# A change to a kernel

A Trainium2 kernel in raw Bass. Each change is traced through the code before it is run; then its result is given, and at the end why.

## The inputs

From the reference program:

~~~python
D_MODEL = 1024
BATCH = 1
SEQ = 128
DEPTH = 2
DEC_BATCH = 1
DEC_SEQ = 256
PAST_LEN = 128
GRID_W = 64
N_MIXERS = 2
N_RWKV_LAYERS = (DEPTH + 1) // 2
N_NA_LAYERS = DEPTH // 2
HEAD_DIM = 64
N_HEADS = D_MODEL // HEAD_DIM
DECAY_LORA = 64
ICLR_LORA = 64
GATE_LORA = 128
WIN_ROWS = 8
WIN_COLS = 16
N_GROUPS = 4
EXPERTS_PER_GROUP = 4
N_EXPERTS = N_GROUPS * EXPERTS_PER_GROUP
TOP_K_IN_GROUP = 2
D_EXPERT = 256
N_MOD = 6
NORM_EPS = 1e-6
GN_EPS = 64e-5
ATTN_BLOCK = 128
kernel_name = 'bidir_rwkv7_natten_hmoe_step'
~~~

The reference program's inputs, by name, type and shape:

~~~text
x_prompt: float32 [1, 128, 1024]
x_sample: float32 [1, 256, 1024]
c: float32 [1, 1024]
state_rwkv: float32 [1, 1, 2, 16, 64, 64]
cache_na_k: float32 [1, 1, 128, 16, 64]
cache_na_v: float32 [1, 1, 128, 16, 64]
c_ctx: float32 [1024]
norm_mix: float32 [2, 1024]
norm_ffn: float32 [2, 1024]
ada_w: float32 [2, 1024, 6144]
ada_b: float32 [2, 6144]
rwkv_mu: float32 [1, 6, 1024]
rwkv_w_r: float32 [1, 1024, 1024]
rwkv_w_k: float32 [1, 1024, 1024]
rwkv_w_v: float32 [1, 1024, 1024]
rwkv_w_o: float32 [1, 1024, 1024]
rwkv_w0: float32 [1, 2, 1024]
rwkv_w1: float32 [1, 2, 1024, 64]
rwkv_w2: float32 [1, 2, 64, 1024]
rwkv_a0: float32 [1, 2, 1024]
rwkv_a1: float32 [1, 2, 1024, 64]
rwkv_a2: float32 [1, 2, 64, 1024]
rwkv_g1: float32 [1, 1024, 128]
rwkv_g2: float32 [1, 128, 1024]
rwkv_k_k: float32 [1, 1024]
rwkv_k_a: float32 [1, 1024]
rwkv_r_k: float32 [1, 16, 64]
rwkv_lnx_g: float32 [1, 1024]
rwkv_lnx_b: float32 [1, 1024]
na_w_qkv: float32 [1, 1024, 3072]
na_w_o: float32 [1, 1024, 1024]
na_rpb: float32 [1, 16, 15, 31]
moe_w_grp: float32 [2, 1024, 4]
moe_b_grp: float32 [2, 4]
moe_w_exp: float32 [2, 1024, 16]
moe_b_exp: float32 [2, 16]
moe_w1: float32 [2, 16, 1024, 256]
moe_w3: float32 [2, 16, 1024, 256]
moe_w2: float32 [2, 16, 256, 1024]
final_norm: float32 [1024]
~~~

## The kernel

This version passes the check below. Parts that the changes do not touch are left out, as marked.

~~~python
from contextlib import ExitStack
import numpy as np
import concourse.bass as bass
from concourse import mybir
F32 = mybir.dt.float32
BF16 = mybir.dt.bfloat16
I32 = mybir.dt.int32
ALU = mybir.AluOpType
ACT = mybir.ActivationFunctionType
AX = mybir.AxisListType
P = 128
D = 1024
DC = D // P
# ... lines 14 to 16 left out
H, HD = 16, 64
NS = 6
PIECE = 2048
# ... lines 20 to 29 left out
LEVELS = (4, 5)
# ... lines 31 to 39 left out
S_Y, S_PF, S_PB, S_AF, S_AB, S_R, S_K, S_V, S_NKK = range(9)
NSLAB = 9
def constants():
    s = np.arange(P)
    same = (s[:, None] // HD) == (s[None, :] // HD)
    out = {
        "c_ident": np.eye(P),
        "c_mean": np.full((P, P), 1.0 / D),
        "c_block": same * 1.0,
    }
    hs = np.zeros((P, DC, H))
    for c in range(DC):
        for p in range(P):
            hs[p, c, 2 * c + p // HD] = 1.0
    out["c_headsum"] = hs.reshape(P, DC * H)
    out["c_headcast"] = np.ascontiguousarray(hs.transpose(2, 1, 0)).reshape(H, DC * P)
    reset = np.ones((P, NT, P + 1))
    reset[:, :, 0] = 0.0
    out["c_reset"] = reset.reshape(P, NT * (P + 1))
    earlier = s[:, None] < s[None, :]
    causal = np.zeros((P, 2, 2, P))
    causal[:, 0, 0], causal[:, 0, 1] = earlier, earlier | np.eye(P, dtype=bool)
    causal[:, 1, 0], causal[:, 1, 1] = earlier.T, earlier.T | np.eye(P, dtype=bool)
    out["c_causal"] = causal.reshape(P, 4 * P)
    level = np.zeros((P, 2, len(LEVELS), HD))
    for i, l in enumerate(LEVELS):
        m = 1 << l
        for d in range(2):
            early = [n for n in range(P) if (n // m) % 2 == d]
            for j, n in enumerate(early):
                for t in range(P):
                    level[t, d, i, j] = float(t // (2 * m) == n // (2 * m) and (t // m) % 2 != d)
    out["c_level"] = level.reshape(P, 2 * len(LEVELS) * HD)
    out["c_lower"] = np.tile(np.tril(np.ones((16, 16)), -1).reshape(1, 256), (P, 1))
    col = np.arange(GRID)
    start = np.clip(col - WIN_C // 2, 0, GRID - WIN_C)[:, None]
    cap = np.where((col[None] >= start) & (col[None] < start + WIN_C), 3e38, -BIG)
    out["c_cap"] = np.concatenate([cap[::-1], cap[::-1]])
    sel = np.zeros((P, 4))
    for g in range(4):
        sel[32 * g + np.arange(4), np.arange(4)] = 1.0
    out["c_sel"] = sel
    fold = np.zeros((P, NG + NE))
    for g in range(4):
        fold[32 * g + np.arange(NG + NE), np.arange(NG + NE)] = 1.0
    out["c_fold"] = fold
    out["c_order"] = np.tile(np.arange(EPG, 0, -1.0), (P, NT)).reshape(P, NT * EPG)
    out["c_count"] = np.concatenate([np.tile(s, (P, 1)), s[:, None] + P * np.arange(2 * NT) + 1,
                                     np.tile(BT * np.arange(1.0, THRESHOLDS + 1), (P, 1)),
                                     np.tile([float(b) for pair in PAIR for b in pair] + [-1.0], (P, 1))], 1)
    return {k: np.ascontiguousarray(v, dtype=np.float32) for k, v in out.items()}
class Kernel:
    def __init__(self, nc, a, ctx):
        self.nc, self.a, self.ctx = nc, a, ctx
        self.taken = 0
        self.arrival = []
        self.used = {}
        self.plan = []
        sb = self.sb
        self.slab = sb("slab", [P, NSLAB, SLAB])
        self.ring = sb("ring", [P, NS, PIECE])
        self.ws = sb("ws", [P, 2 * 4864])
        self.ident = sb("ident", [P, P])
        self.mean = sb("mean", [P, P])
        self.vec = sb("vec", [P, NV])
        self.mod = sb("mod", [P, 96, 2])
        self.silu_c = sb("silu_c", [P, DC, 34])
        self.sel = sb("sel", [P, 4])
        self.eps = sb("eps", [P, 1])
        self.omka = sb("omka", [P, DC])
        self.sgate = sb("sgate", [P, T])
        self.s0t = sb("s0t", [P, 2, DC, HD])
        self.ep0 = sb("ep0", [P, 2, DC, NT])
        self.epe = sb("epe", [P, 2, DC, NT])
        self.headsum = sb("headsum", [P, DC, H])
        self.causal = sb("causal", [P, 2, 2, P], BF16)
        self.level = sb("level", [P, 2, len(LEVELS), HD], BF16)
        self.lower = sb("lower", [P, 256])
        self.ones16 = self.slab[:, S_NKK, 0:88].bitcast(BF16)
        spare = self.slab[:, S_K:S_NKK + 1, DC * T:SLAB].bitcast(I32)
        self.overflow_rows = spare[:, 0, 0:OVER]
        self.block_tokens = spare[:, 1, 0:PAIRS]
        self.block_rows = spare[:, 2, 0:PAIRS]
# ... lines 123 to 128 stand in the diff
    def sb(self, name, shape, dt=F32):
        return self.ctx.enter_context(self.nc.sbuf_tensor(name, shape, dt))
    def sem(self, name):
        self.phase_sems.append(self.nc.alloc_semaphore(name=name))
        return self.phase_sems[-1]
    def block(self):
        def run(body):
            with self.nc.Block() as block:
                body(block)
            self.nc.clear_and_free_semaphores(self.phase_sems)
            self.nc.all_engine_barrier()
            self.phase_sems = []
        return run
    def act3(self, s):
        return self.slab[:, s, 0:DC * T].rearrange("p (c t) -> p c t", c=DC)
    def tok3(self, s):
        return self.slab[:, s, 0:NT * D].rearrange("p (n d) -> p n d", n=NT)
    def p4(self, s):
        return self.slab[:, s, :].rearrange("p (c n t) -> p c n t", c=DC, n=NT)
def cols(w, j):
    return w[:, j * 256:(j + 1) * 256].rearrange("(c p) n -> p c n", p=P)
def add_pieces(k):
    a = k.a
    def whole(src, parts=DC):
        return lambda slot: [(k.ring[:, slot, :].rearrange("p (c n) -> p c n", c=parts), src)]
    def lora_in(slot):
        w = k.ring[:, slot, :].rearrange("p (g c n) -> p g c n", g=2, c=DC)
        return ([(w[:, 0, :, 64 * d:64 * d + 64], a["rwkv_w1"][0, d].rearrange("(c p) n -> p c n", p=P))
                 for d in range(2)]
                + [(w[:, 1, :, 64 * d:64 * d + 64], a["rwkv_a1"][0, d].rearrange("(c p) n -> p c n", p=P))
                   for d in range(2)])
    def gate_in(slot):
        w = k.ring[:, slot, 0:D].rearrange("p (c n) -> p c n", c=DC)
        return [(w, a["rwkv_g1"][0].rearrange("(c p) n -> p c n", p=P))]
    def lora_out(slot):
        return [(k.ring[:, slot, 0:D], a["rwkv_w2"][0].rearrange("d r n -> (d r) n")),
                (k.ring[:, slot, D:2 * D], a["rwkv_a2"][0].rearrange("d r n -> (d r) n"))]
    def gate_out(slot):
# ... lines 167 to 173 stand in the diff
    plan += [lora_out] + [None] * NS + [gate_out] + [whole(cols(a["rwkv_w_o"][0], j)) for j in range(4)] + [None] * 8
    def block_piece(name, layer, b):
        def piece(slot):
            return [(k.ring[:, slot, :], a[name][layer][b].rearrange("(p c) n -> p (c n)", p=P))]
        return piece
    def experts(layer):
        return [block_piece(n, layer, b) for s, pair in enumerate(PAIR) if s != SIDE
                for n in ("moe_w1", "moe_w3", "moe_w2") for b in pair if b < NE]
    plan += experts(0)
    plan += [whole(cols(a["na_w_qkv"][0], j)) for j in range(12)]
    plan += [whole(cols(a["na_w_o"][0], j)) for j in range(4)] + [None] * 2 + experts(1)
    k.plan = plan
    raised = [0] * NS
    for n, piece in enumerate(plan):
        raised[n % NS] += 16 * len(piece(n % NS)) if piece else 0
        k.arrival.append(raised[n % NS])
def load_piece(k, eng, n, first=0):
    if n >= len(k.plan) or k.plan[n] is None:
        return
    slot, before = n % NS, n - NS
    while before >= first and k.plan[before] is None and before not in k.used:
        before -= NS
    if before >= first and before in k.used:
        sem, value = k.used[before]
        eng.wait_ge(sem, value)
    for dst, src in k.plan[n](slot):
        eng.dma_start(dst, src).then_inc(k.ring_in[slot], 16)
def load_side(k, eng, layer, pieces):
    for i in pieces:
        name, e = (("moe_w1", "moe_w3", "moe_w2")[i // 2], PAIR[SIDE][i % 2])
        eng.dma_start(k.side[i], k.a[name][layer][e].rearrange("(p c) n -> p (c n)", p=P)).then_inc(k.side_in, 16)
def take_piece(k, eng, n):
    eng.wait_ge(k.ring_in[n % NS], k.arrival[n])
    return k.ring[:, n % NS, :]
def prefetch(k, eng, first, last):
    for n in range(first + NS, last + NS):
        load_piece(k, eng, n, first)
def piece_cols(w):
    return w.rearrange("p (c n) -> p c n", c=DC)
def load_tokens(k, eng, dst, sem):
    eng.dma_start(dst[:, 0, :], k.a["x_prompt"][0]).then_inc(sem, 16)
    eng.dma_start(dst[:, 1:NT, :], k.a["x_sample"][0].rearrange("(n p) d -> p n d", p=P)).then_inc(sem, 16)
def phase_inputs(k):
    nc, a = k.nc, k.a
    consts_in, vec_in, x_in = k.sem("consts_in"), k.sem("vec_in"), k.sem("x_in")
# ... lines 219 to 225 stand in the diff
    pieces = NS
    rvecs = [("norm_mix", 0, 16), ("norm_ffn", 16, 16), ("final_norm", 32, 8), ("c", 40, 8), ("c_ctx", 48, 8),
             ("rwkv_mu", 56, 48), ("rwkv_k_k", 104, 8), ("rwkv_k_a", 112, 8), ("rwkv_r_k", 120, 8)]
    @k.block()
    def _(block):
        @block.sync
        def _(sp):
            sp.dma_start(k.ident[:], a["c_ident"]).then_inc(consts_in, 16)
            for n, at, m in rvecs[0:5]:
# ... lines 235 to 240 stand in the diff
            for n, at, m in rvecs[5:]:
                act.dma_start(rows[0][at:at + m, :], flat(a[n])).then_inc(vec_in, 16)
            for n, at, m in (("rwkv_w0", 0, 16), ("rwkv_a0", 16, 16), ("rwkv_lnx_g", 32, 8), ("rwkv_lnx_b", 40, 8)):
# ... lines 244 to 254 stand in the diff
            nc.scalar.activation(k.silu_c[:, :, 3:4], c2[:, :, 0:1], ACT.Silu).then_inc(sig_c, 1)
            act.wait_ge(x_t, 4)
            nc.scalar.copy(x3[:, 4:8, :], k.psum[:, 4:8, 0:T]).then_inc(x_half, 1)
        @block.gpsimd
        def _(pool):
# ... lines 260 to 268 stand in the diff
            pe.wait_ge(vec_in, 16 * 14)
            at = 0
            for r in rows:
                n = r.shape[0]
# ... lines 273 to 278 stand in the diff
                    pe.wait_ge(vec_ok, 1)
                for n in range(NT):
                    last = nc.tensor.transpose(k.psum[:, c, n * P:(n + 1) * P], xt[:, n, c * P:(c + 1) * P], k.ident[:])
                last.then_inc(x_t, 1)
        @block.vector
        def _(dve):
            dve.wait_ge(vec_t, 1)
            nc.vector.tensor_copy(k.vec[:], vp).then_inc(vec_ok, 1)
            dve.wait_ge(vec_ok, 1)
            nc.vector.tensor_scalar(k.omka[:], k.vec[:, V_KA:V_KA + 8], -1.0, 1.0, ALU.mult, ALU.add).then_inc(x_half, 1)
            dve.wait_ge(x_t, 8)
            nc.vector.tensor_copy(x3[:, 0:4, :], k.psum[:, 0:4, 0:T]).then_inc(x_half, 1)
def flat(ap):
    names = "abcdef"[:len(ap.shape)]
    s = " ".join(names)
    if len(ap.shape) > 1:
        ap = ap.rearrange(f"{s} -> ({s})")
    return ap.rearrange("(r q) -> r q", q=P)
class Norm:
    ACT_PART, POOL_PART, DVE_PART = (0, 2, 4, 6), (1, 3, 5), (7,)
    SQ = 5000
    def __init__(self, k, name, x_slab, h_slab, tmp_slab, v_gain, mod_at, banks):
        self.k, self.mod_at = k, mod_at
        names = ("squared", "added", "summed", "rooted", "inverted", "spread", "scaled", "gained", "moved")
        (self.squared, self.added, self.summed, self.rooted, self.inverted, self.spread, self.scaled, self.gained, self.moved) = (
            k.sem(f"{name}_{n}") for n in names)
        self.x, self.h, self.tmp = k.act3(x_slab), k.act3(h_slab), k.act3(tmp_slab)
        self.gain = k.vec[:, v_gain:v_gain + DC]
        self.ms, self.rstd = k.psum[:, banks[0], 0:NT], k.psum[:, banks[1], 0:T]
        at = self.SQ
        self.total, self.sq = k.ws[:, at:at + T], [k.ws[:, at + T * (i + 1):at + T * (i + 2)] for i in range(2)]
        at += 3 * T
        self.root, self.inverse = k.ws[:, at:at + NT], k.ws[:, at + 4:at + 4 + NT]
        self.warm = k.ws[:, at + 8:at + 9]
        self.gs = k.ws[:, at + 16:at + 32].rearrange("p (c s) -> p c s", s=2)
    def square(self, act, c):
        dst = self.total if c == 0 else self.sq[c % 2]
        if c >= 3:
            act.wait_ge(self.added, c - 2)
        self.k.nc.scalar.activation(dst, self.x[:, c, :], ACT.Square).then_inc(self.squared, 1)
    def add(self, dve, c):
        dve.wait_ge(self.squared, c + 1)
        if c > 1:
            dve.wait_ge(self.added, c - 1)
        self.k.nc.vector.tensor_tensor(self.total, self.total, self.sq[c % 2], ALU.add).then_inc(self.added, 1)
    def mean_of_total(self, pe, sums=DC - 1):
        pe.wait_ge(self.added, sums)
        for n in range(NT):
            last = self.k.nc.tensor.matmul(self.ms[:, n:n + 1], self.total[:, P * n:P * n + P], self.k.mean[:, 0:1],
                                           start=True, stop=True)
        last.then_inc(self.summed, 1)
    def mean_of(self, c, squares):
        for n in range(NT):
            last = self.k.nc.tensor.matmul(self.ms[:, n:n + 1], squares[:, P * n:P * n + P], self.k.mean[:, 0:1],
                                           start=c == 0 and n == 0, stop=c == DC - 1 and n == NT - 1)
        last.then_inc(self.summed, 1)
    def warm_root(self):
        self.k.nc.scalar.activation(self.warm, self.k.eps[:], ACT.Sqrt).then_inc(self.moved, 1)
    def take_root(self, act, sums):
        act.wait_ge(self.summed, sums)
        self.k.nc.scalar.activation(self.root, self.ms, ACT.Sqrt, bias=self.k.eps[:]).then_inc(self.rooted, 1)
    def invert(self, dve):
        dve.wait_ge(self.rooted, 1)
        self.k.nc.vector.reciprocal(self.inverse, self.root).then_inc(self.inverted, 1)
    def broadcast(self, pe):
        pe.wait_ge(self.inverted, 1)
        for n in range(NT):
            last = self.k.nc.tensor.matmul(self.rstd[:, P * n:P * n + P], self.inverse[:, n:n + 1].to_broadcast([P, P]), self.k.ident[:],
                                           start=True, stop=True)
        last.then_inc(self.spread, 1)
    def scale(self, dve):
        dve.wait_ge(self.spread, 1)
        for c in range(DC):
            self.k.nc.vector.tensor_tensor(self.tmp[:, c, :], self.x[:, c, :], self.rstd, ALU.mult).then_inc(self.scaled, 1)
    def gains(self):
        at = self.mod_at + DC
        self.k.nc.vector.scalar_tensor_tensor(self.gs, self.k.mod[:, at:at + DC, :], 1.0,
                                              self.gain.unsqueeze(2).to_broadcast([P, DC, 2]), ALU.add, ALU.mult).then_inc(self.gained, 1)
    def shift_act(self, act, part):
        act.wait_ge(self.gained, 1)
        for c in part:
            act.wait_ge(self.scaled, c + 1)
            for s, (t0, t1) in enumerate(((0, CTX), (CTX, T))):
                self.k.nc.scalar.activation(self.h[:, c, t0:t1], self.tmp[:, c, t0:t1], ACT.Identity,
                                            bias=self.k.mod[:, self.mod_at + c, s:s + 1], scale=self.gs[:, c, s:s + 1]).then_inc(self.moved, 1)
    def shift_on(self, eng, ops, part):
        eng.wait_ge(self.gained, 1)
        for c in part:
            eng.wait_ge(self.scaled, c + 1)
            for s, (t0, t1) in enumerate(((0, CTX), (CTX, T))):
                ops.tensor_scalar(self.h[:, c, t0:t1], self.tmp[:, c, t0:t1], self.gs[:, c, s:s + 1],
                                  self.k.mod[:, self.mod_at + c, s:s + 1], ALU.mult, ALU.add).then_inc(self.moved, 1)
    def scale_final(self, dve):
        dve.wait_ge(self.spread, 1)
        for c in range(DC):
            self.k.nc.vector.scalar_tensor_tensor(self.h[:, c, :], self.x[:, c, :], self.gain[:, c:c + 1], self.rstd,
                                                  ALU.mult, ALU.mult).then_inc(self.scaled, 1)
def phase_ada(k):
    nc = k.nc
    first = k.taken
    k.taken += DC
    multiplied, copied, turned, added = (k.sem(f"ada_{n}") for n in ("multiplied", "copied", "turned", "added"))
    rows = k.ws[:, 0:512]
    acc = k.psum[:, 1, :].rearrange("p (t g x) -> p g t x", t=4, g=4)[:, :, :, 0:2]
    norm = Norm(k, "mix0", S_Y, S_PF, S_NKK, V_NMIX, 0, (2, 3))
    squares = k.act3(S_AF)
    @k.block()
    def _(block):
# ... lines 387 to 398 stand in the diff
                    norm.broadcast(pe)
            pe.wait_ge(copied, 1)
            for t in range(4):
                last = nc.tensor.transpose(k.psum[:, 1, P * t:P * t + P], rows[:, P * t:P * t + P], k.ident[:])
            last.then_inc(turned, 1)
        @block.sync
        def _(sp):
            prefetch(k, sp, first, first + DC - 2)
        @block.scalar
        def _(act):
            norm.warm_root()
            for g in range(4):
                nc.scalar.activation(squares[:, 2 * g:2 * g + 2, :], norm.x[:, 2 * g:2 * g + 2, :], ACT.Square).then_inc(norm.squared, 1)
            norm.take_root(act, 1)
            act.wait_ge(multiplied, DC)
            nc.scalar.copy(rows, k.psum[:, 0, :]).then_inc(copied, 1)
            norm.shift_act(act, (0, 1, 2))
        @block.gpsimd
        def _(pool):
            norm.shift_on(pool, nc.gpsimd, (3, 4))
        @block.vector
        def _(dve):
            for i, m in enumerate((4, 2)):
                dve.wait_ge(norm.squared, 4) if i == 0 else dve.wait_ge(norm.added, 1)
                nc.vector.tensor_tensor(squares[:, 0:m, :], squares[:, 0:m, :], squares[:, m:2 * m, :], ALU.add).then_inc(norm.added, 1)
            dve.wait_ge(norm.added, 2)
            nc.vector.tensor_tensor(norm.total, squares[:, 0, :], squares[:, 1, :], ALU.add).then_inc(norm.added, 1)
            norm.invert(dve)
            norm.scale(dve)
            dve.wait_ge(turned, 1)
            bias = k.vec[:, V_ADAB:V_ADAB + 16].rearrange("p (g t) -> p g t", g=4)
            nc.vector.tensor_tensor(k.mod[:, 0:16, :].rearrange("p (g t) s -> p g t s", g=4), acc,
                                    bias.unsqueeze(3).to_broadcast([P, 4, 4, 2]), ALU.add).then_inc(added, 1)
            dve.wait_ge(added, 1)
            norm.gains()
            norm.shift_on(dve, nc.vector, (5, 6, 7))
def phase_rwkv_project(k):
    nc = k.nc
    first = k.taken
    k.taken += 14
    mixed = k.sem("mixed")
    proj, read_out = k.sem("proj"), k.sem("proj_read")
    step = k.sem("shift_step")
    h, dx = k.act3(S_PF), k.act3(S_PB)
    mix = [k.act3(S_AF), k.act3(S_AB)]
# ... lines 444 to 449 stand in the diff
    @k.block()
    def _(block):
        @block.vector
        def _(dve):
            n = 0
            for t0, t1_ in ((0, CTX), (CTX, T)):
                nc.vector.tensor_tensor(dx[:, :, t0 + 1:t1_ - 1], h[:, :, t0:t1_ - 2], h[:, :, t0 + 2:t1_], ALU.add).then_inc(step, 1)
                nc.vector.tensor_copy(dx[:, :, t0:t0 + 1], h[:, :, t0 + 1:t0 + 2]).then_inc(step, 1)
                nc.vector.tensor_copy(dx[:, :, t1_ - 1:t1_], h[:, :, t1_ - 2:t1_ - 1]).then_inc(step, 1)
            dve.wait_ge(step, 6)
            for g in range(2):
                nc.vector.scalar_tensor_tensor(dx[:, 4 * g:4 * g + 4, :], dx[:, 4 * g:4 * g + 4, :], 0.5,
                                               h[:, 4 * g:4 * g + 4, :], ALU.mult, ALU.subtract).then_inc(step, 1)
            dve.wait_ge(step, 8)
            for i, mu in enumerate(MIX_ORDER):
                if i >= 2:
                    dve.wait_ge(proj, i - 1 if i < 5 else 11)
                for c in range(DC):
                    nc.vector.scalar_tensor_tensor(mix[i % 2][:, c, :], dx[:, c, :], k.vec[:, V_MU + 8 * mu + c:V_MU + 8 * mu + c + 1],
                                                   h[:, c, :], ALU.mult, ALU.add).then_inc(mixed, 1)
        @block.tensor
        def _(pe):
            for i in range(3):
                if i != 1:
                    piece = take_piece(k, pe, first + i // 2)
                w = piece_cols(piece[:, D * (i % 2):D * (i % 2) + D])
                for c in range(DC):
                    pe.wait_ge(mixed, 8 * i + c + 1)
                    last = nc.tensor.matmul(bank(i)[:, 0:T], w[:, c, :], mix[i % 2][:, c, :], start=c == 0, stop=c == DC - 1)
                last.then_inc(proj, 1)
            k.used[first], k.used[first + 1] = (proj, 2), (proj, 3)
            o = 3
            for i in range(3, 5):
                for j in range(4):
                    n = first + 2 + 4 * (i - 3) + j
                    w = piece_cols(take_piece(k, pe, n))
                    for m in range(2):
                        if o >= 8:
                            pe.wait_ge(read_out, o - 7)
                        for c in range(DC):
                            if j == 0 and m == 0:
                                pe.wait_ge(mixed, 8 * i + c + 1)
                            last = nc.tensor.matmul(bank(o)[:, 0:T], w[:, c, m * P:(m + 1) * P], mix[i % 2][:, c, :],
                                                    start=c == 0, stop=c == DC - 1)
                        last.then_inc(proj, 1)
                        o += 1
                    k.used[n] = (proj, o)
            for j in range(4):
                w = piece_cols(take_piece(k, pe, first + 10 + j))
                for n in range(NT):
                    pe.wait_ge(read_out, o - 7)
                    for c in range(DC):
                        if j == 0 and n == 0:
                            pe.wait_ge(mixed, 40 + c + 1)
                        last = nc.tensor.matmul(bank(o)[:, 0:256], mix[1][:, c, n * P:(n + 1) * P], w[:, c, :],
                                                start=c == 0, stop=c == DC - 1)
                    last.then_inc(proj, 1)
                    o += 1
                k.used[first + 10 + j] = (proj, o)
        @block.sync
        def _(sp):
            for n in range(first + NS - 2, first + NS):
                load_piece(k, sp, n, n)
            prefetch(k, sp, first, first + 14)
# ... lines 514 to 521 stand in the diff
            for d in range(2):
                for i in range(2):
                    act.dma_start(k.a["inverses"][d, i].rearrange("(u n) -> u n", u=4)[:, 0:P * P].rearrange("u (s t) -> s u t", t=P),
                                  zeros.rearrange("p (u t) -> p u t", u=4)).then_inc(zero_out, 16)
            act.wait_ge(proj, 1)
            nc.scalar.activation(t1, bank(0)[:, 0:T], ACT.Tanh).then_inc(read_out, 1)
            act.wait_ge(proj, 2)
            nc.scalar.copy(t2, bank(1)[:, 0:T]).then_inc(read_out, 1)
            act.wait_ge(proj, 3)
            nc.scalar.activation(k.sgate[:], bank(2)[:, 0:T], ACT.Sigmoid).then_inc(read_out, 1)
            o = 3
            for dst in (r3, k3):
                for c in range(DC):
                    act.wait_ge(proj, o + 1)
                    nc.scalar.copy(dst[:, c, :], bank(o)[:, 0:T]).then_inc(read_out, 1)
                    o += 1
            for j in range(4):
                for n in range(NT):
                    act.wait_ge(proj, o + 1)
# ... lines 541 to 546 stand in the diff
    k.taken += 1
    names = ("z_done", "z_read", "consts2_in", "scanned", "kk_scaled", "kk_squared", "kk_summed", "kk_copied", "kk_rooted",
             "kk_floored", "kk_inverse", "cast_done", "nkk_ok", "state_in", "state_turned", "state_ok", "edges_ok", "mid_ok",
             "centred", "edge_zero")
    (z_done, z_read, consts2, scanned, kk_scaled, kk_squared, kk_summed, kk_copied, kk_rooted, kk_floored, kk_inverse,
     cast_done, nkk_ok, state_in, state_turned, state_ok, edges_ok, mid_ok, centred, edge_zero) = (k.sem(n) for n in names)
    t1, t2 = k.ws[:, 0:T], k.ws[:, T:2 * T]
    reset = k.ws[:, 768:768 + NT * (P + 1)]
    cast = k.ws[0:H, 1160:1160 + D].rearrange("h (c p) -> h c p", c=DC)
    norm2, norm, inverse = (k.ws[0:H, 2200 + T * i:2200 + T * i + T] for i in range(3))
    mid = [k.ws[:, 3356 + 24 * d:3356 + 24 * d + 24] for d in range(2)]
    state = k.ws[0:HD, 3410:3410 + 2 * D]
    k3, kk, sq = k.act3(S_K), k.act3(S_NKK), k.act3(S_AF)
    rates = k.p4(S_Y)
    def z_bank(d, c):
        return k.psum[:, 3 * d + c % 3, 0:T]
    @k.block()
    def _(block):
        @block.tensor
        def _(pe):
            w = take_piece(k, pe, first)
            def outer(i, src):
                for d in range(2):
                    rows = slice(HD * d, HD * d + HD)
                    for c in range(DC):
                        o = 16 * i + 8 * d + c
                        if c >= 3:
                            pe.wait_ge(z_read, o - 2)
                        elif i:
                            pe.wait_ge(z_read, 8 * (2 * i + d - 1))
                        nc.tensor.matmul(z_bank(d, c), w[rows, D * i + c * P:D * i + c * P + P], src[rows, :],
                                         start=True, stop=True).then_inc(z_done, 1)
            outer(0, t1)
            pe.wait_ge(consts2, 32)
            for c in range(DC):
                pe.wait_ge(kk_squared, c + 1)
                last = nc.tensor.matmul(k.psum[0:H, 6, 0:T], k.headsum[:, c, :], sq[:, c, :], start=c == 0, stop=c == DC - 1)
            last.then_inc(kk_summed, 1)
            outer(1, t2)
            k.used[first] = (z_done, 32)
            pe.wait_ge(z_read, 32)
            pe.wait_ge(state_in, 16)
            for d in range(2):
                for c in range(DC):
                    last = nc.tensor.transpose(k.psum[:, d, HD * c:HD * c + HD], state[:, D * d + c * P:D * d + c * P + P],
                                               k.ident[0:HD, 0:HD])
            last.then_inc(state_turned, 1)
            pe.wait_ge(kk_inverse, 1)
            for c in range(DC):
                if c >= 4:
                    pe.wait_ge(nkk_ok, c - 3)
                nc.tensor.matmul(k.psum[:, 2 + c % 4, 0:T], cast[:, c, :], inverse, start=True, stop=True).then_inc(cast_done, 1)
        @block.sync
        def _(sp):
            sp.dma_start(reset, k.a["c_reset"]).then_inc(consts2, 16)
            sp.dma_start(k.ws[0:H, 1160:1160 + D], k.a["c_headcast"]).then_inc(consts2, 16)
            sp.dma_start(state.rearrange("i (e h j) -> i e h j", e=2, h=H),
                         k.a["state_rwkv"][0, 0].rearrange("e h i j -> i e h j")).then_inc(state_in, 16)
            for i in range(4):
                load_ada(k, sp, i)
            prefetch(k, sp, first, first + 1)
        @block.scalar
        def _(act):
            act.wait_ge(edge_zero, 1)
            for d in range(2):
                if d == 1:
                    act.wait_ge(scanned, 8)
                for c in range(DC):
                    act.wait_ge(z_done, 8 * d + c + 1)
                    nc.scalar.activation(rates[:, c, :, 1:P + 1], z_bank(d, c).rearrange("p (n t) -> p n t", n=NT),
                                         ACT.Sigmoid, bias=k.vec[:, V_W0 + 8 * d + c:V_W0 + 8 * d + c + 1]).then_inc(z_read, 1)
            for c in range(DC):
                act.wait_ge(kk_scaled, c + 1)
                nc.scalar.activation(sq[:, c, :], kk[:, c, :], ACT.Square).then_inc(kk_squared, 1)
            act.wait_ge(kk_summed, 1)
            for d in range(2):
                dst = k.act3((S_AF, S_AB)[d])
                for c in range(DC):
                    act.wait_ge(z_done, 16 + 8 * d + c + 1)
                    nc.scalar.activation(dst[:, c, :], z_bank(d, c), ACT.Sigmoid,
# ... lines 627 to 635 left out
        def _(dve):
# ... lines 637 to 640 left out
            for d in range(2):
                p = k.slab[:, (S_PF, S_PB)[d], :].rearrange("p (c t) -> p c t", c=DC)
                src = k.slab[:, S_Y, :].rearrange("p (c t) -> p c t", c=DC)
# ... lines 644 to 646 left out
            for d in range(2):
                p = k.slab[:, (S_PF, S_PB)[d], :].rearrange("p (n t) -> p n t", t=P + 1)
# ... lines 649 to 660 left out
            for d, (e, n) in enumerate(((k.ep0, 1), (k.epe, 2))):
                nc.vector.tensor_tensor(k.s0t[:, d, :, :], k.psum[:, d, :].rearrange("p (c i) -> p c i", c=DC),
                                        e[:, d, :, n:n + 1].to_broadcast([P, DC, HD]), ALU.mult).then_inc(state_ok, 1)
# ... lines 664 to 668 left out
def load_ada(k, eng, i):
    n, half = divmod(i, 2)
    layer, j = ADA[n]
    src = k.a["ada_w"][layer].rearrange("(c p) n -> p c n", p=P)[:, 4 * half:4 * half + 4, 512 * j:512 * j + 512]
    eng.dma_start(k.ring[:, ADA_SLOTS[i % 4], :].rearrange("p (c n) -> p c n", c=4), src).then_inc(k.ada_in[i % 4], 16)
def phase_scan(k):
    nc = k.nc
    WORDS = 4864
    k.taken += NS
# ... lines 678 to 688 left out
    LV = len(LEVELS)
# ... lines 690 to 700 left out
    class Dir:
# ... lines 702 to 736 left out
        def halves(self, x, level):
            return x.rearrange("p u (b h m) -> p u b h m", h=2, m=1 << level)
# ... lines 739 to 747 left out
    def _(block):
        @block.tensor
        def _(pe):
# ... lines 751 to 794 left out
            def select(m):
                pe.wait_ge(ada_ok, m + 1)
                for t in range(4):
                    last = nc.tensor.matmul(k.psum[:, 2, 4 * t:4 * t + 4], D2[0].rows[:, P * t:P * t + P], k.sel[:],
# ... lines 799 to 805 left out
            for step, q in ROUNDS:
# ... lines 807 to 824 left out
                for i, l in enumerate(LEVELS):
# ... lines 826 to 933 left out
        def _(act):
# ... lines 935 to 966 left out
            for step, q in ROUNDS:
# ... lines 968 to 980 left out
                for i, l in enumerate(LEVELS):
# ... lines 982 to 1004 left out
        def _(dve):
# ... lines 1006 to 1013 left out
            def scaled_rest(d, q, n, odd, r):
# ... lines 1015 to 1017 left out
                res, key = (k.act3(i)[:, bass.ds(2 * q, 2), toks] for i in (S_R, S_K))
# ... lines 1019 to 1031 left out
            def masked(r, d, i):
# ... lines 1033 to 1036 left out
                for part, cols in ((slice(0, P), b.late), (b.early, b.early)):
                    mask = k.causal[part, d, :, cols].unsqueeze(1).to_broadcast([part.stop - part.start, 4, 2, 64])
# ... lines 1039 to 1048 left out
            for step, q in ROUNDS:
# ... lines 1050 to 1058 left out
                for i, l in enumerate(LEVELS):
                    for d, b in enumerate(D2):
                        dve.wait_ge(t_done[d], LV * r + i + 1)
                        src = k.psum[:, b.bank, 0:256].rearrange("p (u b m) -> p u b m", u=4, m=1 << l)
                        mask = k.level[:, d, i, :].rearrange("p (b m) -> p b m", m=1 << l)
# ... lines 1064 to 1110 left out
        def _(pool):
# ... lines 1112 to 1116 left out
            def solve(r):
# ... lines 1118 to 1133 left out
                lower = k.lower[0:64].rearrange("p (i j) -> p i j", i=16)
                nc.gpsimd.tensor_tensor(solution, small, lower, ALU.mult).then_inc(solved, 1)
                nc.gpsimd.tensor_tensor(solution_t, small.rearrange("p i j -> p j i"), lower.rearrange("p i j -> p j i"),
# ... lines 1137 to 1146 left out
            for step, q in ROUNDS:
                odd = q % 2
                r = 4 * step + q
                for d, b in enumerate(D2):
                    n = TILE[step][d]
                    pool.wait_ge(y_ok[d], 2 * r + 2)
                    nc.gpsimd.tensor_copy(b.v.rearrange("p c e n -> p (c e n)"),
                                          k.tok3(S_V)[:, n, bass.ds(256 * q, 256)]).then_inc(staged[d], 1)
# ... lines 1155 to 1171 left out
        def _(sp):
# ... lines 1173 to 1220 left out
            for n in range(k.taken, k.taken + 4):
# ... lines 1222 to 1228 left out
def phase_rwkv_out(k):
    nc = k.nc
    first = k.taken
    k.taken += 13
# ... lines 1233 to 1244 left out
    af, ab, r3, k3, v3, xt, x = (k.act3(S_AF), k.act3(S_AB), k.act3(S_R), k.act3(S_K), k.tok3(S_V), k.tok3(S_NKK), k.act3(S_AB))
    @k.block()
    def _(block):
        @block.tensor
        def _(pe):
# ... lines 1250 to 1265 left out
            for c in range(DC):
                pe.wait_ge(y_squared, c + 1)
                last = nc.tensor.matmul(k.psum[0:H, 2, 0:T], k.headsum[:, c, :], sq[:, c, :], start=c == 0, stop=c == DC - 1)
# ... lines 1269 to 1280 left out
            g2 = take_piece(k, pe, first)
# ... lines 1282 to 1290 left out
            k.used[first] = (g_done, 8)
            for o in range(DC):
                if o % 2 == 0:
                    w = piece_cols(take_piece(k, pe, first + 1 + o // 2))
# ... lines 1295 to 1303 left out
                k.used[first + 1 + o // 2] = (o_done, o + 1)
# ... lines 1305 to 1308 left out
        def _(sp):
# ... lines 1310 to 1312 left out
            prefetch(k, sp, first - NS + 4, first)
# ... lines 1314 to 1350 left out
        def _(dve):
            nc.vector.tensor_scalar(omka2, k.omka[:], 2.0, None, ALU.mult).then_inc(omka2_ok, 1)
            dve.wait_ge(omka2_ok, 1)
            for c in range(DC):
                dve.wait_ge(mean_done, c + 1)
                nc.vector.scalar_tensor_tensor(y[:, c, :], k.psum[:, c % 2, 0:T], -1.0 / HD, y[:, c, :], ALU.mult, ALU.add).then_inc(less_mean, 1)
# ... lines 1357 to 1369 left out
            nc.vector.tensor_scalar(var, k.psum[0:H, 2, 0:T], 1.0 / HD, GN_EPS, ALU.mult, ALU.add).then_inc(var_eps, 1)
# ... lines 1371 to 1403 left out
def phase_router(k, layer, h_slab):
# ... lines 1405 to 1449 left out
    def _(block):
# ... lines 1451 to 1458 left out
        def _(pe):
# ... lines 1460 to 1480 left out
            for n in range(NT):
                for m in range(n + 1):
                    nc.tensor.matmul(k.psum[:, 7, NE * n:NE * n + NE], k.causal[:, 0, 0, :] if m == n else ones,
# ... lines 1484 to 1589 left out
def phase_moe(k, layer, x_slab, name, v_gain, mod_at):
    nc, a = k.nc, k.a
    first = k.taken
    ringed = [(s, kind, g) for s, pair in enumerate(PAIR) if s != SIDE for kind in range(3) for g, b in enumerate(pair) if b < NE]
    k.taken += len(ringed)
# ... lines 1595 to 1598 left out
    over_in = [k.sem(f"moe{layer}_over_in{i}") for i in range(NS)]
# ... lines 1600 to 1603 left out
    got = [k.tok3(S_K), k.tok3(S_V)]
# ... lines 1605 to 1614 left out
    rows = [k.slab[:, S_R, D * i:D * i + D] for i in range(2)]
    cols_ = [k.slab[:, S_Y, D * i:D * i + D].rearrange("p (c s) -> p c s", c=DC) for i in range(2)]
    ys = [k.slab[:, i, 2 * D:3 * D] for i in (S_Y, S_R)]
# ... lines 1618 to 1627 left out
    def taken(pe, s, kind, g):
        if (s, kind, g) in ringed:
            return take_piece(k, pe, first + ringed.index((s, kind, g)))
        i = side_at(s, kind, g)
        if s == SIDE:
            pe.wait_ge(k.side_in, 16 * NS * (layer + 1))
# ... lines 1634 to 1636 left out
    def spent(s, kind, g, event):
        if (s, kind, g) in ringed:
            k.used[first + ringed.index((s, kind, g))] = event
# ... lines 1640 to 1642 left out
    def _(block):
        @block.tensor
        def _(pe):
# ... lines 1646 to 1654 left out
            def inner(s):
                pe.wait_ge(turn_read, 2 * s + 2)
                for kind in range(2):
                    if kind:
                        pe.wait_ge(*((hid_ok, s) if s else (last_ok, 1)))
                    w = [piece_cols(taken(pe, s, kind, g)) for g in groups(s)]
# ... lines 1661 to 1677 left out
            def outer(s):
                w = [taken(pe, s, 2, g).rearrange("p (f n) -> p f n", f=2) for g in groups(s)]
# ... lines 1680 to 1722 left out
        def _(sp):
            prefetch(k, sp, first, first + len(ringed) - 3)
# ... lines 1725 to 1729 left out
            for n in range(first + len(ringed) - 3, first + len(ringed)):
                load_piece(k, sp, n + NS, first)
# ... lines 1732 to 1848 left out
def phase_qkv(k):
    nc, a = k.nc, k.a
    first = k.taken
    k.taken += 12
# ... lines 1853 to 1857 left out
    h, q3, k3, v3 = k.act3(S_Y), k.act3(S_PF), k.act3(S_PB), k.tok3(S_V)
# ... lines 1859 to 1862 left out
    slabs = k.slab[:, S_R:S_K + 1, :].rearrange("p s n -> p (s n)")
    bias = slabs[:, 0:H * 6 * GRID].rearrange("p (h e n) -> p h e n", h=H, e=6)
    k_tok, v_tok = k.slab[:, S_NKK, 0:D], k.slab[:, S_NKK, D:2 * D]
    kc = k.slab[:, S_NKK, 2 * D:3 * D].rearrange("p (c t) -> p c t", c=DC)
# ... lines 1867 to 1869 left out
    def _(block):
        @block.tensor
        def _(pe):
            o = 0
            for j in range(12):
                w = piece_cols(take_piece(k, pe, first + j))
# ... lines 1876 to 1885 left out
                k.used[first + j] = (proj, o)
# ... lines 1887 to 1897 left out
        def _(sp):
            sp.dma_start(k_tok, a["cache_na_k"][0, 0].rearrange("t h d -> t (h d)")).then_inc(ctx_in, 16)
            sp.dma_start(v_tok, a["cache_na_v"][0, 0].rearrange("t h d -> t (h d)")).then_inc(ctx_in, 16)
            prefetch(k, sp, first, first + 12)
# ... lines 1902 to 1907 left out
        def _(act):
# ... lines 1909 to 1919 left out
            for o in range(28):
                act.wait_ge(proj, o + 1)
                if o < 8:
                    nc.scalar.mul(q3[:, o, CTX:T].rearrange("p (r n) -> p r n", n=GRID),
                                  bank(o)[:, CTX:T].rearrange("p (r n) -> p r n", n=GRID)[:, :, ::-1], HD ** -0.5).then_inc(q_lat, 1)
                    nc.scalar.mul(q3[:, o, 0:CTX], bank(o)[:, 0:CTX], HD ** -0.5).then_inc(read_out, 1)
# ... lines 1926 to 1942 left out
def phase_attention(k):
# ... lines 1944 to 1946 left out
    q3, k3, v3, ot = k.act3(S_PF), k.act3(S_PB), k.tok3(S_V), k.act3(S_Y)
    slabs = k.slab[:, S_R:S_K + 1, :].rearrange("p s n -> p (s n)")
    bias = slabs[:, 0:H * 6 * GRID].rearrange("p (h n) -> p h n", h=H)
    v_ctx = k.slab[:, S_NKK, D:2 * D]
    kc = k.slab[:, S_NKK, 2 * D:3 * D].rearrange("p (c t) -> p c t", c=DC)
# ... lines 1952 to 2125 left out
def phase_na_out(k):
    nc = k.nc
    first = k.taken
    k.taken += 6
# ... lines 2130 to 2133 left out
    def _(block):
        @block.tensor
        def _(pe):
            for m in range(DC):
                if m % 2 == 0:
                    w = piece_cols(take_piece(k, pe, first + m // 2))
# ... lines 2140 to 2145 left out
                k.used[first + m // 2] = (done, m + 1)
# ... lines 2147 to 2206 left out
INPUTS = ["x_prompt", "x_sample", "c", "state_rwkv", "cache_na_k", "cache_na_v", "c_ctx", "norm_mix", "norm_ffn",
          "ada_w", "ada_b", "rwkv_mu", "rwkv_w_r", "rwkv_w_k", "rwkv_w_v", "rwkv_w_o", "rwkv_w0", "rwkv_w1", "rwkv_w2",
# ... lines 2209 to 2211 left out
OUTPUTS = [("y_prompt", (1, CTX, D)), ("y_sample", (1, LAT, D)), ("new_state", (1, 1, 2, H, HD, HD)),
           ("new_k", (1, 1, CTX, H, HD)), ("new_v", (1, 1, CTX, H, HD))]
# ... lines 2214 to 2255 left out
~~~

## The check

Each version is built for the chip and then run in the instruction-level simulator with its race detector on. The run must end, and the outputs must be finite and agree with the reference within bounds. A version can fail by a data race, a semaphore race, a deadlock, NaN or inf, wrong values, a read of memory that it has not written, or a refusal by the build. The simulator fills memory that was never written with NaN and refuses most reads of bytes that still belong to an earlier tile.

## Change 1, to the kernel above

~~~diff
--- before.py
+++ after.py
@@ -123,6 +123,8 @@
         self.psum = ctx.enter_context(nc.psum_tensor("psum", [P, 8, 512], F32))
         self.side = [self.slab[:, i, D:D + PIECE] for i in (S_PB, S_AF, S_K, S_V, S_NKK, S_PF)]
         self.side_in = nc.alloc_semaphore(name="side_in")
+        self.head_in = [nc.alloc_semaphore(name=f"head_in{i}") for i in range(2)]
+        self.head = [self.slab[:, i, 0:PIECE] for i in (S_K, S_V)]
         self.ring_in = [nc.alloc_semaphore(name=f"ring_in{i}") for i in range(NS)]
         self.phase_sems = []
         self.ada_in = [nc.alloc_semaphore(name=f"ada_in{i}") for i in range(4)]
@@ -167,7 +169,7 @@
         return [(k.ring[:, slot, 0:D], a["rwkv_g2"][0])]
     def ada_rows(c):
         return lambda slot: [(k.ring[:, slot, :], a["ada_w"][0, P * c:P * c + P, 0:PIECE])]
-    plan = [ada_rows(c) for c in range(DC)]
+    plan = [ada_rows(c) for c in range(NS)] + [None] * (DC - NS)
     plan += [lora_in, gate_in]
     for n in ("rwkv_w_r", "rwkv_w_k", "rwkv_w_v"):
         plan += [whole(cols(a[n][0], j)) for j in range(4)]
@@ -219,7 +221,6 @@
     vec_t, vec_ok, x_t, x_half = k.sem("vec_t"), k.sem("vec_ok"), k.sem("x_t"), k.sem("x_half")
     sig_c, masks_in = k.sem("sig_c"), k.sem("masks_in")
     rows = [k.ws[0:n, 128 * i:128 * i + 128] for i, n in enumerate((128, 48, 96))]
-    masks = k.ws[:, 512:512 + 4 * P + 2 * len(LEVELS) * HD]
     xt = k.tok3(S_R)
     x3 = k.act3(S_Y)
     vp = k.psum[:, 0, 0:NV]
@@ -235,6 +236,8 @@
                 sp.dma_start(rows[0][at:at + m, :], flat(a[n])).then_inc(vec_in, 16)
             for n in range(pieces):
                 load_piece(k, sp, n)
+            for c in range(NS, DC):
+                sp.dma_start(k.head[c - NS], a["ada_w"][0, P * c:P * c + P, 0:PIECE]).then_inc(k.head_in[c - NS], 16)
         @block.scalar
         def _(act):
             load_tokens(k, act, xt, x_in)
@@ -244,11 +247,6 @@
                 act.dma_start(rows[1][at:at + m, :], flat(a[n])).then_inc(vec_in, 16)
             act.dma_start(rows[2], flat(a["ada_b"])).then_inc(vec_in, 16)
             act.dma_start(k.mean[:], a["c_mean"]).then_inc(masks_in, 16)
-            act.dma_start(k.sel[:], a["c_sel"]).then_inc(masks_in, 16)
-            act.dma_start(k.headsum[:], a["c_headsum"].rearrange("p (c h) -> p c h", c=DC)).then_inc(masks_in, 16)
-            act.dma_start(k.lower[:], a["c_lower"]).then_inc(masks_in, 16)
-            act.dma_start(masks[:, 0:4 * P], a["c_causal"]).then_inc(masks_in, 16)
-            act.dma_start(masks[:, 4 * P:], a["c_level"]).then_inc(masks_in, 16)
             act.wait_ge(vec_ok, 1)
             c2 = k.vec[:, V_C:V_C + 16].rearrange("p (s c) -> p c s", s=2)
             nc.scalar.activation(k.silu_c[:, :, 2:3], c2[:, :, 1:2], ACT.Silu).then_inc(sig_c, 1)
@@ -260,9 +258,6 @@
             nc.gpsimd.memset(k.silu_c[:, :, 0:2], 0.0).then_inc(sig_c, 1)
             nc.gpsimd.memset(k.silu_c[:, :, 4:34], 0.0).then_inc(sig_c, 1)
             nc.gpsimd.memset(k.eps[:], EPS).then_inc(sig_c, 1)
-            pool.wait_ge(masks_in, 96)
-            nc.gpsimd.tensor_copy(k.causal[:].rearrange("p d k t -> p (d k t)"), masks[:, 0:4 * P]).then_inc(sig_c, 1)
-            nc.gpsimd.tensor_copy(k.level[:].rearrange("p d l t -> p (d l t)"), masks[:, 4 * P:]).then_inc(sig_c, 1)
         @block.tensor
         def _(pe):
             pe.wait_ge(consts_in, 16)
@@ -273,6 +268,7 @@
                 last = nc.tensor.transpose(vp[:, at:at + n], r, k.ident[0:n, 0:n])
                 at += n
             last.then_inc(vec_t, 1)
+            pe.wait_ge(masks_in, 16)
             pe.wait_ge(x_in, 32)
             for c in range(DC - 1, -1, -1):
                 if c == 0:
@@ -387,12 +383,17 @@
         @block.tensor
         def _(pe):
             for c in range(DC):
-                w = take_piece(k, pe, first + c)
+                if c < NS:
+                    w = take_piece(k, pe, first + c)
+                else:
+                    pe.wait_ge(k.head_in[c - NS], 16)
+                    w = k.head[c - NS]
                 for g in range(4):
                     last = nc.tensor.matmul(k.psum[32 * g:32 * g + 32, 0, :], k.silu_c[:, c, 2:34], w[:, 512 * g:512 * g + 512],
                                             start=c == 0, stop=c == DC - 1)
                 last.then_inc(multiplied, 1)
-                k.used[first + c] = (multiplied, c + 1)
+                if c < NS:
+                    k.used[first + c] = (multiplied, c + 1)
                 if c == 4:
                     norm.mean_of_total(pe, 3)
                 if c == 5:
@@ -444,6 +445,7 @@
     r3, k3, v3 = k.act3(S_R), k.act3(S_K), k.tok3(S_V)
     t1, t2 = k.ws[:, 0:T], k.ws[:, T:2 * T]
     zeros, zero_ok, zero_out = k.slab[:, S_NKK, 0:512], k.sem("zero_ok"), k.sem("zero_out")
+    masks, masks_in, tables_in, masks_ok = k.ws[:, 2000:2000 + 4 * P + 2 * len(LEVELS) * HD], k.sem("late_masks_in"), k.sem("tables_in"), k.sem("masks_ok")
     MIX_ORDER = [1, 4, 5, 0, 2, 3]
     def bank(o):
         return k.psum[:, o % 8, :]
@@ -514,8 +516,16 @@
         @block.gpsimd
         def _(pool):
             nc.gpsimd.memset(zeros, 0.0).then_inc(zero_ok, 1)
+            pool.wait_ge(masks_in, 32)
+            nc.gpsimd.tensor_copy(k.causal[:].rearrange("p d k t -> p (d k t)"), masks[:, 0:4 * P]).then_inc(masks_ok, 1)
+            nc.gpsimd.tensor_copy(k.level[:].rearrange("p d l t -> p (d l t)"), masks[:, 4 * P:]).then_inc(masks_ok, 1)
         @block.scalar
         def _(act):
+            act.dma_start(masks[:, 0:4 * P], k.a["c_causal"]).then_inc(masks_in, 16)
+            act.dma_start(masks[:, 4 * P:], k.a["c_level"]).then_inc(masks_in, 16)
+            act.dma_start(k.sel[:], k.a["c_sel"]).then_inc(tables_in, 16)
+            act.dma_start(k.headsum[:], k.a["c_headsum"].rearrange("p (c h) -> p c h", c=DC)).then_inc(tables_in, 16)
+            act.dma_start(k.lower[:], k.a["c_lower"]).then_inc(tables_in, 16)
             act.wait_ge(zero_ok, 1)
             act.dma_start(k.a["y_rows"].rearrange("(p a) (b n) -> p (a b) n", p=P, n=512),
                           zeros.unsqueeze(1).to_broadcast([P, 4 * T // P, 512])).then_inc(zero_out, 16)
@@ -541,6 +551,7 @@
                     nc.scalar.copy(v3[:, n, 256 * j:256 * j + 256], bank(o)[:, 0:256]).then_inc(read_out, 1)
                     o += 1
             act.wait_ge(zero_out, 80)
+            act.wait_ge(tables_in, 48)
 def phase_rwkv_rates(k):
     nc = k.nc
     first = k.taken
~~~

### Trace

1. Hunks in order.
 - Constructor: adds `head_in[0..1]` (allocated outside `phase_sems`) and `head`, the views of slabs S_K and S_V, columns 0:2048.
 - Plan: entries 6 and 7 become None. The length is unchanged.
 - `phase_inputs`: the `masks` view of ws 512:1280 goes.
 - sync: two new DMAs into `head`.
 - scalar: five table DMAs go, and only c_mean still raises `masks_in`.
 - gpsimd: the wait for 96 and two copies go.
 - tensor: new wait `masks_in` 16.
 - `phase_ada`: PE takes chunks 6 and 7 from `head`, and `k.used` is set only for c<6.
 - `phase_rwkv_project`: new `masks` at ws 2000:2768, three semaphores, five DMAs on scalar, two Pool copies, and a final wait `tables_in` 48.

2. Ring bookkeeping. With NS=6 and DC=8, piece n sits in slot n%6. Pieces 0..5 fill slots 0..5. Entries 6 and 7 add nothing to `raised`. Lora_in is 8 (slot 2), gate_in is 9 (slot 3), and 10 and 11 are in slots 4 and 5; 12 and 13 are in slots 0 and 1. `arrival[12]` is 16+0+16=32, where the old plan gave 48. The value is computed from the same list that issues the loads, so the target follows the change. `arrival[8]` is 16+64=80, since `lora_in` returns four pairs.

3. Could an `ada` prefetch miss its guard? `prefetch(k, sp, first, first + DC - 2)` runs n=6..11 with first=0. For n=6 and 7, `k.plan[n] is None` returns early. For n=8, before=2 and `used[2]=(multiplied, 3)`, so sync waits for the third chunk. For n=11, before=5 and the wait is `multiplied` 6. The tensor body is written before the sync body, so `used` is filled. All four guards stand.

4. Pieces 12 and 13 load in the projection through `load_piece(k, sp, n, n)`, where before=n-6 is below first, so there is no wait. The last reads of slots 0 and 1 are chunks 0 and 1 in `phase_ada`, one block earlier. What does the boundary order? In `phase_ada`, Pool writes h and raises only `norm.moved`, which nothing waits for, yet projection DVE reads h in its first instruction and the semaphores are cleared. The given version passes with that, so block exit plus `all_engine_barrier` must cover completion of engine work. DMA completion is a separate matter and, for the sync and scalar DMAs here, needs waits. From n=14 the projection's prefetch has before=8 with `used[8]=(proj, 2)`, unchanged.

5. New operand `head`. Columns 0:2048 of S_K and S_V hold [128,2048] fp32, and the source `a["ada_w"][0, P * c:P * c + P, 0:PIECE]` has that shape for c=6 and 7. Does anything else touch those slabs meanwhile? In `phase_inputs`, xt is S_R and x3 is S_Y. In `phase_ada`, the norm has x in S_Y, h in S_PF and tmp in S_NKK, with squares in S_AF. None is S_K or S_V. The spare views begin at DC*T=3072 and are past 2048. The next writers are the scalar copies into k3 and v3 in the projection, after the barrier that follows the PE reads.

6. Arrival of `head`. Each semaphore receives exactly one DMA of 16, and PE runs `pe.wait_ge(k.head_in[c - NS], 16)` before its matmuls. The Trainium skill's DMA page says only the full 16 means all the data landed, and that is the count waited for. The DMA may still be flying over the end of `phase_inputs`; its semaphore is outside `phase_sems`, so no clear meets it. The matmul slice `w[:, 512 * g:512 * g + 512]` ends at 2048 for g=3. Chunk 7 has stop=True and `multiplied` reaches 8, as scalar's wait DC asks.

7. `phase_inputs` waits. Removed increments: five of 16 on `masks_in` and two on `sig_c`. The only wait for 96 went too. Every line of that phase is shown, and no wait on `sig_c` is among them. PE's new wait of 16 is met by c_mean alone, which scalar issues before `act.wait_ge(vec_ok, 1)`. `vec_ok` comes from DVE after `vec_t`, which PE raises before the new wait. There is no cycle. `vec_in` still counts 5+4+5=14 DMAs. The mean table is therefore landed before `phase_ada` uses it.

8. Moved tables: does any reader precede the projection? `k.headsum` is first read in the rates phase, `k.level`, `k.lower` and `k.sel` in the scan, and `k.causal` in the scan and the router. `phase_ada` turns `rows` by `k.ident` and uses `k.mean`; its printed tensor body contains no sel. The projection body reads none of the five.

9. Projection scratch. `masks` is 512+256=768 words at ws 2000:2768, below 9728. In the same phase t1 and t2 take 0:768. The norm of the phase before used 5000 upward, and its rows took 0:512. No overlap inside the phase. The DMAs write 512 words from c_causal and 256 from c_level, matching `2 * len(LEVELS) * HD` = 256. Pool waits `masks_in` 32; the two DMAs share a semaphore, but the target is their full sum, so a partial mix cannot meet it. The copies then go SBUF to SBUF, fp32 to bf16, legal for GpSimd.

10. Is scratch reused too soon? In the rates phase, sync loads c_headcast into ws[0:16, 1160:2184], and 2000:2184 is inside the new `masks`. norm2 at 2200:2584 overlaps as well. If Pool's copies could be pending, this would be a race, since nobody waits for `masks_ok`. Step 4 applies: Pool's pending `moved` work at the end of `phase_ada` is in the same position, and block exit covers it. So the copies, and the `masks_ok` increments, are ordered before the clear and the new DMA.

11. DMA semaphores cleared at projection end. `tables_in` gets three DMAs, 48, waited by scalar's last line. `zero_out` gets 1+4 DMAs, 80, waited. `masks_in` is waited by Pool. So sel, headsum and lower are landed before rates. Does the early issue block scalar? Those five DMAs carry no wait and stand before `act.wait_ge(zero_ok, 1)`, and Pool's zero memset stands before its wait for 32, so neither queue waits on the other in a circle.

12. Semaphore total: two more persist, three more in the projection, which printed lines show with few. The heaviest phases are left out, so their margin cannot be formed. End-of-kernel handling of persistent semaphores is also left out.

13. Weighing. No fault is found in the printed lines. The riskiest access is the rates DMA into ws 1160:2184 over the bytes Pool read from `masks`, closed by the block exit and `all_engine_barrier` in `block()`. Next is the PE read of `head`, closed by its own wait for 16. The forecast is that the version should pass, with a small residue for the unseen semaphore margin.

Verdict before the run: it passes the check (chance of passing: 90 in 100).

### Result

The version passed the check. It also gave the right result on a Trainium2 chip.

## Why change 1 passed

A near version failed with a semaphore race:

~~~text
SemaphoreRace: PE (I-203) waits for semaphore $101 head_in >= 16, which can be met by SP (I-64) (incremented it to 16) and also by SP (I-65) (incremented it to 32): on hardware the wait may pass after either.
~~~

From that version to this one:

~~~diff
--- before.py
+++ after.py
@@ -124,5 +124,5 @@
         self.side = [self.slab[:, i, D:D + PIECE] for i in (S_PB, S_AF, S_K, S_V, S_NKK, S_PF)]
         self.side_in = nc.alloc_semaphore(name="side_in")
-        self.head_in = nc.alloc_semaphore(name="head_in")
+        self.head_in = [nc.alloc_semaphore(name=f"head_in{i}") for i in range(2)]
         self.head = [self.slab[:, i, 0:PIECE] for i in (S_K, S_V)]
         self.ring_in = [nc.alloc_semaphore(name=f"ring_in{i}") for i in range(NS)]
@@ -170,5 +170,5 @@
     def ada_rows(c):
         return lambda slot: [(k.ring[:, slot, :], a["ada_w"][0, P * c:P * c + P, 0:PIECE])]
-    plan = [ada_rows(c) for c in range(NS)]
+    plan = [ada_rows(c) for c in range(NS)] + [None] * (DC - NS)
     plan += [lora_in, gate_in]
     for n in ("rwkv_w_r", "rwkv_w_k", "rwkv_w_v"):
@@ -238,5 +238,5 @@
                 load_piece(k, sp, n)
             for c in range(NS, DC):
-                sp.dma_start(k.head[c - NS], a["ada_w"][0, P * c:P * c + P, 0:PIECE]).then_inc(k.head_in, 16)
+                sp.dma_start(k.head[c - NS], a["ada_w"][0, P * c:P * c + P, 0:PIECE]).then_inc(k.head_in[c - NS], 16)
         @block.scalar
         def _(act):
@@ -373,5 +373,5 @@
     nc = k.nc
     first = k.taken
-    k.taken += NS
+    k.taken += DC
     multiplied, copied, turned, added = (k.sem(f"ada_{n}") for n in ("multiplied", "copied", "turned", "added"))
     rows = k.ws[:, 0:512]
@@ -387,5 +387,5 @@
                     w = take_piece(k, pe, first + c)
                 else:
-                    pe.wait_ge(k.head_in, 16 * (c - NS + 1))
+                    pe.wait_ge(k.head_in[c - NS], 16)
                     w = k.head[c - NS]
                 for g in range(4):
@@ -405,5 +405,5 @@
         @block.sync
         def _(sp):
-            prefetch(k, sp, first, first + NS - 2)
+            prefetch(k, sp, first, first + DC - 2)
         @block.scalar
         def _(act):
~~~

The riskiest place is the pair of loads into `k.head`. They are issued back to back on `sp`, and PE reads each chunk separately in `phase_ada`. The passing version allocates `head_in0` and `head_in1`. Each DMA raises its own through `.then_inc(k.head_in[c - NS], 16)`, and PE waits with `pe.wait_ge(k.head_in[c - NS], 16)`. One increment of 16 can meet each wait, so 16 means that chunk has landed.

The near version had one `head_in` and waited for `16 * (c - NS + 1)`. For c=6 the target is 16, and the message names PE I-203 as met by SP I-64 or SP I-65. The deciding rule is in the message. The Trainium skill's DMA page agrees: two DMAs in flight on one semaphore can fill a partial count, so it asks for one semaphore per in-flight slot. The c=7 wait for 32 was a full sum.

The moved tables hold because their shared semaphores are waited only at full sums: `pool.wait_ge(masks_in, 32)` for two DMAs and `act.wait_ge(tables_in, 48)` for three. The scratch at ws 2000:2768 is reused in the rates phase by c_headcast at 1160:2184, likely kept apart by the block end and `all_engine_barrier`. Padding the plan with `[None] * (DC - NS)` keeps indices and slots aligned with `k.taken += DC`.

The trace in hindsight. The forecast was right. Step 6 decided it: each head semaphore receives exactly one DMA of 16, which is the point the near version broke. Steps 9 and 11 applied the same care to the shared semaphores, with 32 for two DMAs, 48 for three and 80 for five. Recounted: `arrival[12]` is 32, `arrival[8]` is 80, `vec_in` is 14 DMAs, and the masks take 768 words. Steps 4 and 10 inferred from the passing kernel that block exit covers pending engine work; the clean run agrees with that for this program. Step 12 left the semaphore total open because phases are left out; the build settles it. Step 8 could not see the left-out lines of the rates phase.

To carry over. When a change sends several DMAs to separate buffers and a consumer takes them one by one, check that each wait counts a single DMA's semaphore or the full sum of all that share it, or that every increment it does not count is ordered after the wait or after the increments it counts.
